# A change to a kernel

A Trainium2 kernel in raw Bass. Each change is traced through the code before it is run; then its result is given, and at the end why.

## The inputs

From the reference program:

~~~python
D_MODEL = 1024
BATCH = 1
SEQ = 512
DEPTH = 1
GRID_W = 64
CTX_LEN = 256
N_MIX_GROUPS = 4
D_GROUP = D_MODEL // N_MIX_GROUPS
D_MIX = N_MIX_GROUPS * D_GROUP
A_HEADS = 4
A_QK = 32
A_V = D_GROUP // A_HEADS
Q_BLOCK = 128
ROPE_BASE = 10000.0
B_HEADS = 4
B_DIM = D_GROUP // B_HEADS
WIN_R = 8
WIN_C = 16
POOL_SIZES = (2, 4, 8, 16)
POOL_CH = D_GROUP // len(POOL_SIZES)
HY_CH = D_GROUP
HY_ORDER = 2
HY_SHORT = 3
HY_BANDS = 16
HY_EMB = 1 + 2 * HY_BANDS
HY_HIDDEN = 64
HY_SIN_FREQ = 1.0
HY_MIN_DECAY = math.log(1e-2) / 1.5
HY_MAX_DECAY = math.log(1e-2) / 0.3
D_IN = 2 * A_HEADS * 2 * A_QK + A_HEADS * A_V + 3 * B_HEADS * B_DIM + D_GROUP + (HY_ORDER + 1) * HY_CH
N_EXPERTS = 16
N_EXPERT_GROUPS = 4
TOPK_GROUPS = 1
TOP_K = 2
D_EXPERT = 512
EPS = 1e-6
F32 = jnp.float32
ATTN_HEADS = 8
KV_HEADS = 2
Q_PER_KV = ATTN_HEADS // KV_HEADS
HEAD_DIM = 64
D_ATTN = ATTN_HEADS * HEAD_DIM
D_KV = KV_HEADS * HEAD_DIM
WINDOW = 128
BLOCK = 128
NUM_BUCKETS = 32
D_SSM = 512
def setup_inputs(seed=0):
    out = dict(first_inputs(seed))
    for name, value in second_inputs(seed + 1).items():
        if name != "x":
            out[name + "_2"] = value
    return out
def setup_inputs(seed=0):
    import zlib
    import numpy as np
    out = dict(_drawn_inputs(seed))
    spreads = {}
    factors = {'a_lambda': 8.0,
     'b_rpb': 8.0,
     'norm_gain_2': 8.0,
     'b_gate_2': 8.0,
     'attn_sink_2': 8.0,
     'rel_bias_table_2': 3.624,
     'ssm_a_re_2': 64.0,
     'ssm_a_im_2': 47.6,
     'ssm_log_dt_2': 49.744,
     'ssm_b_re_2': 64.0,
     'ssm_b_im_2': 64.0,
     'ssm_c_re_2': 64.0,
     'ssm_c_im_2': 64.0,
     'b_glu_2': 39.57}
    for name, (base, spread) in spreads.items():
        noise = np.random.default_rng([zlib.crc32(name.encode()), seed]).standard_normal(out[name].shape)
        drawn = base * np.exp(spread * noise) if base else spread * noise
        out[name] = jnp.asarray(drawn.astype(out[name].dtype))
    for name, factor in factors.items():
        out[name] = (out[name] * factor).astype(out[name].dtype)
    return out
~~~

## The kernel

This version passes the check below. Parts that the changes do not touch are left out, as marked.

~~~python
from contextlib import ExitStack
import math
import numpy as np
import concourse.bass as bass
from concourse import mybir
F32 = mybir.dt.float32
F32R = mybir.dt.float32r
ALU = mybir.AluOpType
ACT = mybir.ActivationFunctionType
AX_X = mybir.AxisListType.X
P = 128
D = 1024
KD = D // P
T = 512
C = 256
TC = T + C
QT = T // P
KT = TC // P
EPS = 1e-6
SLAB = 4096
# ... lines 21 to 36 left out
EXPERTS, EGROUPS, PER_GROUP = 16, 4, 4
DE = 512
PICKS = 2
OVER_MAX = (PICKS * T - 1) // P
# ... lines 41 to 70 left out
N_BEFORE_MOE = 19
N_BEFORE_OUT = 17
SLOT_OF = [slot for _, slot in SLABS_FIRST] + [1, 2, 0, 1, 2] + [2, 1, 0, 2]
SECOND_CONV = [("u_tr", 1)] + [("fwd", 1, f) for f in range(QT)] + [("inv", 1, c) for c in range(2)]
CONV_AT = {1: 0, 3: 1, 6: 2, 9: 3, 11: 4, 15: 5}
def turns(a, n):
    if a != "b":
        yield from [("s", 0, c) for c in range(2 if a == "a" else 1)]
    for i in range(n + 1):
        ahead, behind = i + 1 < n and not (a == "b" and i == 0), i >= 1
# ... lines 81 to 104 left out
        key = SECOND_CONV[turn[1]]
# ... lines 106 to 131 left out
class Units:
# ... lines 133 to 138 left out
        for n, (key, engine) in enumerate(units):
# ... lines 140 to 143 left out
    def slot(self, key):
        return self.at[key] % PSLOTS
# ... lines 146 to 152 left out
GQ = GP // Q_SSM
CH = 16
STEP = 8
NCH = T // STEP
# ... lines 157 to 178 left out
def enumerate_rounds(n):
    for turn in turns("g", n):
# ... lines 181 to 185 left out
            yield 2 * n - 2, None
        if kind == "o":
            yield 2 * i + 3, None
        elif turn == ("s", 1, 0):
# ... lines 190 to 196 stand in the diff
    for i, turn in enumerate_rounds(n):
        u += [unit_of("g", turn)] if turn else [((kind, q, *j), "act") for kind, q, *j in ssm_units(i)]
    u += [(("glu", 0), "act"), (("glu", 1), "act")]
    u += [(("ba", j), "dve") for j in range(4)]
    u += [(("bs", j), "dve") for j in range(4)]
    u += [(("o2", j), "dve") for j in range(4)]
    u += [(("n5",), "dve")]
    return u
LATE = [(name, j) for name in ("ba", "bs", "o2") for j in range(4)]
def two_blocks(nc, xT_d, ctxT_d, slabs_d, vec_d, row_d, small_d, tab_d, bias_b_d, moe_d, g_bias_d, ssm_B_d,
               ssm_C_d, u_scr, y_scr, token_list, stream_rows, y_rows, prep_scr, gate_scr, zs_scr, out_d):
    U = Units(units_of_block_one() + units_after_moe())
    slab_at = {k: n for n, k in enumerate(SLABS)}
    with ExitStack() as ctx:
        twin = {}
        def sb(name, shape):
            start = nc.sbuf_base
            whole = ctx.enter_context(nc.sbuf_tensor(name, shape, F32))
            if name in ("hT", "ring", "arena"):
                twin[name] = nc.alloc_sbuf_tensor_at(name + "_r", shape, F32R, offset=start)
            return whole
        def sem(name):
# ... lines 219 to 224 stand in the diff
        row = sb("row", [P, ROW["f_b3"][0]])
        ident = sb("ident", [P, P])
        ones = sb("ones", [P, P])
        mod = sb("mod", [P, 48, 2])
        ada_sel = sb("ada_sel", [P, 2])
        gain1 = sb("gain1", [P, 8, 2])
        gain2 = sb("gain2", [P, 8])
        rstd = sb("rstd", [P, TC])
        fnorm = sb("fnorm", [P, 4])
        lam = sb("lam", [P, 8])
        stat = sb("stat", [P, 8, 8])
        tie_t = sb("tie_t", [P, 2, 4, 4])
        o_root = sb("o_root", [P, QT * HEADS])
        post = sb("post", [P, 2, 256])
        router_w = sb("router_w", [P, KD, EXPERTS])
# ... lines 240 to 242 left out
        def region(start, shape):
            n = int(np.prod(shape))
            assert start + n <= arena.shape[1], (start, shape)
            names = "abcd"[:len(shape)]
            flat = arena[:, start:start + n]
            if len(shape) == 1:
                return flat
            return flat.rearrange(f"p ({' '.join(names)}) -> p {' '.join(names)}",
                                  **{c: s for c, s in zip(names, shape)})
        R_FWD, R_INV, R_KS, R_HY, R_QKV = 0, 4096, 8192, 12288, 12288 + 6160
# ... lines 253 to 263 left out
        sq = region(R_HY, [KD, TC])
# ... lines 265 to 323 left out
        moe_w_hi = [region(8192, [SLAB]), region(22720, [SLAB]), region(0, [SLAB])]
        moe_w_lo = [region(18000, [SLAB]), hT_flat[:, 0:SLAB], region(4096, [SLAB])]
# ... lines 326 to 387 left out
        in_hi = [ssm_W.rearrange("p a b c -> p (a b c)")[:, KD * P * n:KD * P * n + KD * P].rearrange("p (k c) -> p k c", k=KD)
# ... lines 389 to 400 left out
        sq2 = region(0, [KD, T])
        def U_g(g):
            return hT[:, g // 4, T + NCH * (g % 4):T + NCH * (g % 4) + NCH]
        def rounded(x):
            return bass.AP(twin[x.tensor.name], x.offset, x.ap)
        def as_float(x):
            return rounded(x).bitcast(F32)
        def split_weights(n):
            if n < N_GATE:
                half = gate_half(n // 2).rearrange("p (k c) -> p k c", k=KD)
                return half[:, :, P * (n % 2):P * (n % 2) + P]
# ... lines 412 to 417 left out
        def gate_half(m):
            at_ = 2048 * ((m + 1) % 2)
            return ring[:, 2, at_:at_ + 2048]
# ... lines 421 to 426 stand in the diff
            w = slab(("in2", j))[:, 0:KD * cols].rearrange("p (k c) -> p k c", k=KD)
            return w[:, :, P * (n % 4):P * (n % 4) + P]
        def in2_chunk_done(eng, n):
# ... lines 430 to 440 left out
        def V(name, lo=0, hi=None):
            a, b = VEC[name]
            return vec[:, a + lo:(b if hi is None else a + hi)]
# ... lines 444 to 446 left out
        s_filled = sem("s_filled")
        s_act_read = sem("s_act_read")
        s_dve_read = sem("s_dve_read")
# ... lines 450 to 474 left out
        s_sq = sem("s_sq")
# ... lines 476 to 487 left out
        s_mean = sem("s_mean")
# ... lines 489 to 512 left out
        s_moe_hi = [sem(f"s_moe_hi{j}") for j in range(3)]
        s_moe_lo = [sem(f"s_moe_lo{j}") for j in range(3)]
        s_w1x = sem("s_w1x")
# ... lines 516 to 520 left out
        s_moe_y = sem("s_moe_y")
        s_y_act = sem("s_y_act")
        s_rows = sem("s_rows")
        s_back = [sem(f"s_back{t}") for t in range(QT)]
# ... lines 525 to 530 stand in the diff
        s_prep_pb, s_prep_ca, s_prep_ed = sem("s_prep_pb"), sem("s_prep_ca"), sem("s_prep_ed")
        s_out_pb, s_out_ca, s_out_ed = sem("s_out_pb"), sem("s_out_ca"), sem("s_out_ed")
        s_ed = sem("s_ed")
        s_uperm = sem("s_uperm")
# ... lines 535 to 559 left out
        s_moe_w = [sem(f"s_moe_w{j}") for j in range(3)]
# ... lines 561 to 568 left out
        def bank(key, half):
            return PS[:, 2 * U.slot(key) + half, :]
# ... lines 571 to 573 left out
        def banks_free(eng, key):
            was = U.before(key)
            if was is not None:
                eng.wait_ge(s_act_read if U.by[was] == "act" else s_dve_read, U.released[was])
        def read(eng, key):
            eng.wait_ge(s_act_read if U.by[key] == "act" else s_dve_read, U.released[key])
        def filled(eng, key):
            eng.wait_ge(s_filled, U.full(key))
# ... lines 582 to 593 left out
        def _(sp):
            sp.dma_start(vec[:], vec_d).then_inc(s_small, 16)
            sp.dma_start(row[:], row_d[:, 0:ROW["f_b3"][0]]).then_inc(s_small, 16)
            sp.dma_start(ident[:], small_d["ident"]).then_inc(s_small, 16)
# ... lines 598 to 602 left out
            def load(n):
                key = SLABS[n]
                slot = SLOT_OF[n]
                earlier = [m for m in range(n) if SLOT_OF[m] == slot]
                if earlier and not N_BEFORE_OUT <= n < N_BEFORE_MOE + RING:
                    filled(sp, last_unit[SLABS[earlier[-1]]])
                cols = slice(0, 2048) if key == ("in2", 4) else slice(0, SLAB)
                sp.dma_start(ring[:, slot, cols], slabs_d[n, :, cols]).then_inc(s_slab[slot], 16)
            def load_gate(m):
# ... lines 612 to 615 left out
                cols = slice(2048 * (m % 2), 2048 * (m % 2) + 2048)
# ... lines 617 to 627 left out
            sp.dma_start(xT[:], xT_d).then_inc(s_x, 16)
            sp.dma_start(hT[:, :, T:TC], ctxT_d).then_inc(s_x, 16)
# ... lines 630 to 646 left out
            def stack(to, of, parts):
                for h in range(2):
                    for c in range(2):
                        rows = slice(64 * h + 32 * c, 64 * h + 32 * c + 32)
                        for b in parts:
                            sp.dma_start(as_float(to[32 * b:32 * b + 32, 2 * h + c:2 * h + c + 5:4]),
                                         as_float(of[rows])).then_inc(s_stack, 16)
# ... lines 654 to 661 left out
            sp.dma_start(y_rows[P * EXPERTS:], tab_d["no_token"].rearrange("(a b) c -> a (b c)", b=D)[0:1]
                         .broadcast_to([P * OVER_MAX, D])).then_inc(s_y_clear, 16)
# ... lines 664 to 686 left out
            for n in range(3):
                sp.dma_start(ring[:, n], moe_d[n]).then_inc(s_moe_w[n], 16)
# ... lines 689 to 691 left out
            tiles = sp.value_load(tiles_i[0:1, 0:1], min_val=0, max_val=OVER_MAX) + EXPERTS
            def expert_of(j):
                return sp.value_load(expert_i[0:1, bass.ds(j, 1)], min_val=0, max_val=EXPERTS - 1)
            def load_w1_w3(j):
                e = expert_of(j)
                sp.wait_ge(s_moe_lo[0], 2 * j)
                sp.dma_start(ring[:, 0], moe_d[bass.ds(3 * e, 1)].rearrange("a p c -> p (a c)")).then_inc(s_moe_w[0], 16)
                sp.wait_ge(s_moe_lo[1], 2 * j)
                sp.dma_start(ring[:, 1], moe_d[bass.ds(3 * e + 1, 1)].rearrange("a p c -> p (a c)")).then_inc(s_moe_w[1], 16)
            def load_w2(j):
                e = expert_of(j)
                sp.wait_ge(s_moe_lo[2], 2 * j)
                sp.dma_start(ring[:, 2], moe_d[bass.ds(3 * e + 2, 1)].rearrange("a p c -> p (a c)")).then_inc(s_moe_w[2], 16)
            load_w1_w3(1)
# ... lines 706 to 715 stand in the diff
            sp.dma_start(u_scr.rearrange("(q p) n -> p q n", p=P), u_perm).then_inc(s_uscr, 16)
            sp.wait_ge(s_uscr, 16)
            for s in range(STEP):
# ... lines 719 to 721 left out
            def load_bias(pair):
                if pair:
                    sp.wait_ge(s_gmax, QT * pair)
                else:
                    filled(sp, ("n4",))
# ... lines 727 to 769 left out
            for k in range(KD):
                sp.wait_ge(s_final, k + 1)
                sp.dma_start(out_d[:, k], hT[:, k, 0:T]).then_inc(s_out, 16)
            sp.wait_ge(s_out, 16 * KD)
        @block.gpsimd
        def _(pool):
            nc.gpsimd.memset(ones[:], 1.0).then_inc(s_const, 1)
# ... lines 777 to 789 left out
            def load_bc(q):
                cols = slice(CH * GQ * q, CH * GQ * (q + 1))
                pool.dma_start(prep_B.rearrange("p a b c d -> p a b (c d)"), ssm_B_d[:, :, :, cols]).then_inc(s_bc, 16)
# ... lines 793 to 846 left out
            tiles = pool.value_load(tiles_i[0:1, 0:1], min_val=0, max_val=OVER_MAX) + EXPERTS
# ... lines 848 to 912 left out
        def _(act):
            steps = [0]
            def then(ins):
                steps[0] += 1
                ins.then_inc(s_act, 1)
                act.wait_ge(s_act, steps[0])
# ... lines 919 to 933 left out
            def root(job, x):
                act.wait_ge(s_mean, job)
                nc.scalar.activation(x, x, ACT.Sqrt).then_inc(s_root, 1)
# ... lines 937 to 1030 left out
            for a in ("a", "b"):
                base = 0 if a == "a" else 2 * n
                for turn in turns(a, n):
# ... lines 1034 to 1051 left out
                    elif turn[0] == "t":
# ... lines 1053 to 1057 left out
                        nc.scalar.activation(probT_a if a == "a" else probT_b, both(key)[:, 0:TC], ACT.Copy).then_inc(s_act_read, 1)
# ... lines 1059 to 1064 left out
                    elif turn[0] == "ot_a":
                        filled(act, key)
                        nc.scalar.activation(mixT[:, 0:2], both(key).rearrange("p (a b) -> p a b", a=2),
                                             ACT.Copy).then_inc(s_act_read, 1)
# ... lines 1069 to 1079 left out
            for k in range(KD):
                act.wait_ge(s_x1, k + 1)
                nc.scalar.activation(sq[:, k, 0:T], xT[:, k], ACT.Square).then_inc(s_sq, 1)
# ... lines 1083 to 1092 left out
            tiles = act.value_load(tiles_i[0:1, 0:1], min_val=0, max_val=OVER_MAX) + EXPERTS
            act.wait_ge(s_y_clear, 16)
            def moe_high(n, j, again=True):
                act.wait_ge(s_moe_w[n], 16 * j + 16)
                if again:
                    act.wait_ge((s_w1x, s_w3x, s_moe_y)[n], j)
                for c in range(2):
                    cols = slice(2048 * c, 2048 * c + 2048)
                    nc.scalar.activation(rounded(moe_w_hi[n][:, cols]), ring[:, n, cols], ACT.Copy).then_inc(s_moe_hi[n], 1)
            def moe_y_out(j, first=False):
# ... lines 1103 to 1107 left out
                nc.scalar.activation(y_tile, PS[:, 6:8, :].rearrange("p a b -> p (a b)"), ACT.Copy).then_inc(s_y_act, 1)
                act.wait_ge(s_y_act, j + 1)
                act.dma_start(y_rows[bass.ds(P * j, P), :], y_tile).then_inc(s_rows, 16)
            def gT_high(j):
                act.wait_ge(s_moe_gtr, j + 1)
                nc.scalar.activation(rounded(moe_gT_hi.rearrange("p a b -> p (a b)")), PS[:, 4, :],
                                     ACT.Copy).then_inc(s_moe_gT_hi, 1)
            def moe_tile(j, behind):
# ... lines 1116 to 1118 left out
                nc.scalar.activation(rounded(taken_hi.rearrange("p a b -> p (a b)")),
                                     PS[:, 2:4, :].rearrange("p a b -> p (a b)"), ACT.Copy).then_inc(s_taken_hi, 1)
                moe_high(0, j, behind >= 1)
                if behind >= 2:
                    moe_y_out(j - 2)
                moe_high(1, j, behind >= 1)
                act.wait_ge(s_w1x, j + 1)
                if behind >= 1:
                    act.wait_ge(s_moe_g, j)
                nc.scalar.activation(moe_s, PS[:, 0, :], ACT.Silu).then_inc(s_silu_m, 1)
                if behind >= 1:
                    gT_high(j - 1)
                    if behind == 1:
                        act.wait_ge(s_rows, 16)
                    moe_high(2, j - 1, behind >= 2)
            moe_tile(0, 0)
# ... lines 1135 to 1143 stand in the diff
                    return
                slab_here(act, ("in2", n // 4))
# ... lines 1146 to 1159 stand in the diff
            def in2_unit(key):
                if key[0] == "q":
                    copy_unit(key, q_g[:, 2 * key[1]:2 * key[1] + 2], two(key), B_SCALE)
                elif key[0] == "kv":
                    filled(act, key)
                    nc.scalar.activation(v_T, bank(key, 1), ACT.Copy)
                    nc.scalar.activation(k_g[:, 0], bank(key, 0), ACT.Copy)
                    nc.scalar.activation(k_g[0:64, 1], bank(key, 0)[64:128], ACT.Copy)
                    nc.scalar.activation(k_g[64:128, 1], bank(key, 0)[0:64], ACT.Copy).then_inc(s_act_read, 1)
# ... lines 1169 to 1182 left out
            def high(n):
# ... lines 1184 to 1193 left out
                nc.scalar.activation(rounded(w_hi[:, n % 2, 0:w.shape[1]]), w, ACT.Copy).then_inc(s_w_hi, 1)
            def gate_raw(n):
# ... lines 1196 to 1199 left out
                nc.scalar.activation(gate_stage[:, c], bank(key, 0), ACT.Identity,
                                     bias=V("b_gate", KD * c + m, KD * c + m + 1)).then_inc(s_act_read, 1)
# ... lines 1202 to 1204 left out
            def z_high(c):
# ... lines 1206 to 1209 left out
                nc.scalar.activation(rounded(z_hi[c]), z_a[:, c], ACT.Copy).then_inc(s_z_hi, 1)
# ... lines 1211 to 1239 left out
            for round_, turn in enumerate_rounds(n):
# ... lines 1241 to 1258 left out
                cols = P * len(window(i % QT))
# ... lines 1260 to 1269 left out
                elif turn[0] == "t":
# ... lines 1271 to 1273 left out
                    nc.scalar.activation(g_probT[:, :, 0:cols], two(key, cols), ACT.Copy).then_inc(s_act_read, 1)
# ... lines 1275 to 1292 left out
            for c in range(4):
                act.wait_ge(s_ssm_out, c + 1)
                nc.scalar.activation(rounded(u_hi[:, c]), u_y[:, c], ACT.Copy).then_inc(s_u_hi, 1)
# ... lines 1296 to 1302 left out
            def merged_high(m):
                act.wait_ge(s_merged, m + 1)
                nc.scalar.activation(rounded(merged_hi[:, m]), merged[:, m], ACT.Copy).then_inc(s_m_hi, 1)
# ... lines 1306 to 1311 left out
            merged_high(KD - 1)
            for n in range(N_GATE + 10 + KD, N_SPLIT):
                high(n)
# ... lines 1315 to 1321 stand in the diff
            def then(ins):
                steps[0] += 1
                ins.then_inc(s_dve, 1)
                dve.wait_ge(s_dve, steps[0])
            dve.wait_ge(s_small, 64)
            for j in range(2):
# ... lines 1328 to 1333 left out
                nc.vector.tensor_scalar(arg, bank(key, 0)[0:64, :], V(name)[0:64], None,
                                        ALU.add).then_inc(s_dve_read, 1)
# ... lines 1336 to 1343 left out
            def ada(j):
# ... lines 1345 to 1347 left out
                nc.vector.tensor_tensor(mod[:, a:b], bank(key, 0)[:, 0:8].rearrange("p (a b) -> p a b", b=2),
                                        V("ada_b", a, b)[:, :, None].broadcast_to([P, b - a, 2]),
                                        ALU.add).then_inc(s_dve_read, 1)
            ada(0)
            dve.wait_ge(s_decay_in, 32)
            for t in range(QT):
                key = ("f3", t)
                filled(dve, key)
                nc.vector.tensor_tensor(filt[:, t].rearrange("p a b c -> p (a b c)"), both(key),
                                        f_b3.rearrange("p a b c -> p (a b c)"), ALU.add).then_inc(s_dve_read, 1)
                read(dve, key)
                dve.sem_inc(s_filt_raw, 1)
# ... lines 1360 to 1363 left out
            for t in range(QT):
# ... lines 1365 to 1367 left out
                nc.vector.tensor_tensor(even_odd[:, 1, t], filt[:, t, :, 0], filt[:, t, :, 1],
                                        ALU.subtract).then_inc(s_eo, 1)
# ... lines 1370 to 1377 left out
            nc.vector.tensor_scalar(fnorm[:], bank(key, 0)[:, 0:8:2], EPS, None, ALU.add).then_inc(s_dve_read, 1)
            read(dve, key)
            dve.sem_inc(s_mean, 1)
# ... lines 1381 to 1383 left out
            def norm(key, n):
                filled(dve, key)
                nc.vector.tensor_scalar(rstd[:, 0:n], both(key)[:, 0:n], 1.0 / D, EPS, ALU.mult,
                                        ALU.add).then_inc(s_dve_read, 1)
                read(dve, key)
                dve.sem_inc(s_mean, 1)
            def inverse(job, x):
                dve.wait_ge(s_root, job)
                then(nc.vector.reciprocal(x, x))
# ... lines 1393 to 1407 left out
            def prep_params():
# ... lines 1409 to 1441 left out
                for j in range(1, STEP):
                    a, nx = asc[:, :, j], asc[:, :, j + 1]
# ... lines 1444 to 1513 left out
            def prep_ed(q):
# ... lines 1515 to 1519 left out
                for m in (1, 2, 4, 8, 16, 32):
                    a, nx = prep_E[:, :, :, 0:m], prep_E[:, :, :, m:2 * m]
# ... lines 1522 to 1796 left out
            nc.vector.scalar_tensor_tensor(out=rk_slot, in0=rk_c, scalar=-float(P), in1=rank_of, op0=ALU.mult,
                                           op1=ALU.add).then_inc(s_dve_read, 1)
# ... lines 1799 to 1816 left out
            dve.sem_inc(s_route, 1)
# ... lines 1818 to 1821 left out
            dve.sem_inc(s_route, 1)
            tiles = dve.value_load(tiles_i[0:1, 0:1], min_val=0, max_val=OVER_MAX) + EXPERTS
            def moe_low(n, j):
                for c in range(2):
                    cols = slice(2048 * c, 2048 * c + 2048)
                    dve.wait_ge(s_moe_hi[n], 2 * j + c + 1)
                    nc.vector.tensor_tensor(rounded(moe_w_lo[n][:, cols]), ring[:, n, cols], as_float(moe_w_hi[n][:, cols]),
                                            ALU.subtract).then_inc(s_moe_lo[n], 1)
            def gT_low(j):
                dve.wait_ge(s_moe_gT_hi, j + 1)
                flat = "p a b -> p (a b)"
                nc.vector.tensor_tensor(rounded(moe_gT_lo.rearrange(flat)), PS[:, 4, :], as_float(moe_gT_hi.rearrange(flat)),
                                        ALU.subtract).then_inc(s_moe_gT_lo, 1)
            def moe_tile(j, behind):
                dve.wait_ge(s_taken_hi, j + 1)
                flat = "p a b -> p (a b)"
                nc.vector.tensor_tensor(rounded(taken_lo.rearrange(flat)), PS[:, 2:4, :].rearrange(flat),
                                        as_float(taken_hi.rearrange(flat)), ALU.subtract).then_inc(s_taken_lo, 1)
                moe_low(0, j)
                moe_low(1, j)
                if behind >= 1:
                    gT_low(j - 1)
                    moe_low(2, j - 1)
                dve.wait_ge(s_silu_m, j + 1)
                dve.wait_ge(s_w3x, j + 1)
# ... lines 1847 to 1857 stand in the diff
                nc.vector.scalar_tensor_tensor(out=moe_y[:, t], in0=moe_hi[:, t], scalar=rk_at[:, 2, 1, t:t + 1],
                                               in1=moe_y[:, t], op0=ALU.mult, op1=ALU.add).then_inc(s_moe_sum, 1)
            for j in range(4):
                key = ("y_tr", j)
                filled(dve, key)
                for c in range(2):
                    k = 2 * j + c
                    ins = nc.vector.scalar_tensor_tensor(out=xT[:, k], in0=bank(key, c), scalar=mod[:, 40 + k, 0:1],
                                                         in1=xT[:, k], op0=ALU.mult, op1=ALU.add)
                    if c:
                        ins.then_inc(s_dve_read, 1)
                        read(dve, key)
# ... lines 1870 to 1893 stand in the diff
                                        ALU.subtract).then_inc(s_h_lo, 1)
# ... lines 1895 to 1900 stand in the diff
                        nc.vector.tensor_copy(u_perm[:, c].rearrange("p (s k) -> p s k", s=STEP),
                                              u_T[:, c].rearrange("p (k s) -> p s k", s=STEP)).then_inc(s_uperm, 1)
            n = PAIRS * QT
            nc.vector.tensor_scalar(neg_sink, R("sink"), -1.0, None, ALU.mult).then_inc(s_neg_sink, 1)
            dve.wait_ge(s_neg_sink, 1)
            def g_max(i):
# ... lines 1907 to 1909 left out
                cols = P * len(w)
# ... lines 1911 to 1914 left out
                slot = U.slot(key)
# ... lines 1916 to 1923 left out
            def g_norm(i):
                cols = P * len(window(i % QT))
# ... lines 1926 to 1931 left out
                nc.vector.tensor_tensor(p, p, st[:, 4:6, None].broadcast_to([P, 2, cols]), ALU.mult).then_inc(s_gprob, 1)
            def g_out(i):
# ... lines 1934 to 1939 left out
                nc.vector.tensor_tensor(dst, bank(key, 0)[:, 0:P], dst, ALU.mult).then_inc(s_dve_read, 1)
# ... lines 1941 to 2031 left out
            def branch_a(j):
                key = ("ba", j)
                filled(dve, key)
                for c in range(2):
# ... lines 2036 to 2038 left out
                    if c:
                        ins.then_inc(s_dve_read, 1)
                        read(dve, key)
                        dve.sem_inc(s_ba, 1)
# ... lines 2043 to 2050 left out
            for c in range(4):
                dve.wait_ge(s_u_hi, c + 1)
                nc.vector.tensor_tensor(rounded(u_y[:, c]), u_y[:, c], as_float(u_hi[:, c]), ALU.subtract).then_inc(s_u_lo, 1)
# ... lines 2054 to 2060 left out
            def merged_low(m):
                dve.wait_ge(s_m_hi, m + 1)
                nc.vector.tensor_tensor(rounded(merged[:, m]), merged[:, m], as_float(merged_hi[:, m]), ALU.subtract).then_inc(s_m_lo, 1)
            for j in range(4):
# ... lines 2065 to 2068 left out
                for c in range(2):
# ... lines 2070 to 2072 left out
                    if c:
                        ins.then_inc(s_dve_read, 1)
# ... lines 2075 to 2083 left out
            for j in range(4):
# ... lines 2085 to 2089 left out
                for c in range(2):
                    k = 2 * j + c
                    ins = nc.vector.tensor_tensor(xT[:, k], bank(key, c), xT[:, k], ALU.add)
                    if c:
                        ins.then_inc(s_dve_read, 1)
                        read(dve, key)
                        dve.sem_inc(s_x3, 1)
# ... lines 2097 to 2103 stand in the diff
        @block.tensor
        def _(pe):
            def start_unit(key):
                assert key == U.order[units_done[0]], (key, U.order[units_done[0]])
                units_done[0] += 1
                banks_free(pe, key)
            units_done = [0]
            def products(out, pairs, last=False):
                for n, (lhsT, rhs) in enumerate(pairs):
                    ins = nc.tensor.matmul(out, lhsT, rhs, start=(n == 0), stop=(n == len(pairs) - 1))
                if last:
                    ins.then_inc(s_filled, 1)
                return ins
            def ada(j):
# ... lines 2118 to 2128 left out
                ins.then_inc(s_filled, 1)
            def ada_tr(j):
# ... lines 2131 to 2135 left out
                ins.then_inc(s_filled, 1)
# ... lines 2137 to 2148 left out
            for t in range(QT):
                key = ("f3", t)
                start_unit(key)
                for o in range(2):
                    products(bank(key, o), [(f_small[:, 1, P * t:P * t + P], f_w[:, 128 + 512 * o:640 + 512 * o])],
                             last=(o == 1))
# ... lines 2155 to 2162 left out
            def spectra(f):
                key = ("spec", f)
                start_unit(key)
                for cs in range(2):
                    products(bank(key, cs), [(fwd[:, cs, t, P * f:P * f + P],
                                              even_odd[:, cs, t].rearrange("p a b -> p (a b)")) for t in range(QT)],
                             last=(cs == 1))
# ... lines 2170 to 2175 left out
            for j in range(4):
                o, c = j // 2, j % 2
                products(bank(key, 0)[:, 2 * j:2 * j + 2],
                         [(filt[:, t, o, d, P * c:P * c + P], ones[:, 0:2]) for t in range(QT) for d in range(2)],
                         last=(j == 3))
# ... lines 2181 to 2191 left out
            def chunk(w, col, ctx_cols, out, last, first_time=False):
                cols = slice(T, TC) if ctx_cols else slice(0, T)
# ... lines 2194 to 2206 left out
            def tokens(name, w, col, parts=range(2)):
                for j in parts:
                    key = (name, j)
                    start_unit(key)
                    tiles = range(4 * j, min(4 * j + 4, KT))
                    for t in tiles:
                        products(both(key)[:, 256 * (t % 4):256 * (t % 4) + 256],
                                 [(hT[:, k, P * t:P * t + P], w[:, k, col:col + 256]) for k in range(KD)],
                                 last=(t == tiles[-1]))
# ... lines 2216 to 2280 left out
            def inverse(o, c):
                key = ("inv", o, c)
                start_unit(key)
                pe.wait_ge(s_spec, QT * (o + 1))
                products(bank(key, 0), [(hy_Y[:, f, cs, P * c:P * c + P], inv[:, cs, f])
                                        for cs in range(2) for f in range(QT)], last=True)
# ... lines 2287 to 2296 left out
            def scores(a, i, c):
# ... lines 2298 to 2306 left out
                cols = slice(P * qt, P * qt + P)
# ... lines 2308 to 2324 left out
            for a in ("a", "b"):
                for turn in turns(a, n):
# ... lines 2327 to 2351 left out
                    elif turn[0] == "ot_a":
# ... lines 2353 to 2358 left out
                        ins.then_inc(s_filled, 1)
# ... lines 2360 to 2381 left out
            for k in range(KD):
                pe.wait_ge(s_sq, 2 * KD + k + 1)
                ins = nc.tensor.matmul(bank(key, 0), ones[:], sq[:, k, 0:T], start=(k == 0), stop=(k == KD - 1))
            ins.then_inc(s_filled, 1)
# ... lines 2386 to 2392 left out
            for t in range(QT):
# ... lines 2394 to 2397 left out
                ins.then_inc(s_filled, 1)
# ... lines 2399 to 2410 left out
            tiles = pe.value_load(tiles_i[0:1, 0:1], min_val=0, max_val=OVER_MAX) + EXPERTS
            w1, w3 = (moe_w_lo[n].rearrange("p (k c) -> p k c", k=KD) for n in range(2))
            w2 = moe_w_lo[2].rearrange("p (k c) -> p k c", k=DE // P)
            w1_hi, w3_hi = (moe_w_hi[n].rearrange("p (k c) -> p k c", k=KD) for n in range(2))
            w2_hi = moe_w_hi[2].rearrange("p (k c) -> p k c", k=DE // P)
            def transpose_taken():
                for k in range(KD):
                    ins = nc.tensor.transpose(PS[:, 2 + k // 4, P * (k % 4):P * (k % 4) + P], taken[:, P * k:P * k + P],
                                              ident[:])
                ins.then_inc(s_taken_tr, 1)
            def three(out, x_hi, x_lo, w_hi_, w_lo_, first, last):
                nc.tensor.matmul(out, rounded(x_hi), rounded(w_hi_), start=first, stop=False)
                nc.tensor.matmul(out, rounded(x_lo), rounded(w_hi_), start=False, stop=False)
                return nc.tensor.matmul(out, rounded(x_hi), rounded(w_lo_), start=False, stop=last)
            def expert_in(n, j, w, w_hi_):
                for k in range(KD):
                    if k % 4 == 0:
                        pe.wait_ge(s_moe_lo[n], 2 * j + k // 4 + 1)
                    ins = three(PS[:, n, :], taken_hi[:, k], taken_lo[:, k], w_hi_[:, k], w[:, k], k == 0, k == KD - 1)
                return ins
            def transpose_g(j):
                pe.wait_ge(s_moe_g, j + 1)
# ... lines 2433 to 2439 stand in the diff
                for k in range(DE // P):
                    if k % 2 == 0:
                        pe.wait_ge(s_moe_lo[2], 2 * j + k // 2 + 1)
                    for c in range(2):
                        cols = slice(512 * c, 512 * c + 512)
                        ins = three(PS[:, 6 + c, :], moe_gT_hi[:, k], moe_gT_lo[:, k], w2_hi[:, k, cols], w2[:, k, cols],
                                    k == 0, k == DE // P - 1)
                ins.then_inc(s_moe_y, 1)
            def moe_tile(j, behind):
                pe.wait_ge(s_taken_lo, j + 1)
                if behind >= 1:
                    pe.wait_ge(s_silu_m, j)
                expert_in(0, j, w1, w1_hi).then_inc(s_w1x, 1)
                if behind >= 1:
# ... lines 2454 to 2456 left out
                if behind >= 1:
                    pe.wait_ge(s_moe_g, j)
                expert_in(1, j, w3, w3_hi).then_inc(s_w3x, 1)
                if behind >= 1:
                    expert_out(j - 1, behind >= 2)
            pe.wait_ge(s_taken, 16)
            transpose_taken()
            moe_tile(0, 0)
            moe_tile(1, 1)
# ... lines 2466 to 2472 stand in the diff
            for t in range(QT):
                pe.wait_ge(s_moe_sum, t + 1)
                for k in range(KD):
                    ins = nc.tensor.transpose(bank(("y_tr", k // 2), k % 2)[:, P * t:P * t + P],
                                              moe_y[:, t, P * k:P * k + P], ident[:])
                    if t == QT - 1 and k % 2:
                        ins.then_inc(s_filled, 1)
            def square_sums(key, x, first):
                start_unit(key)
                for k in range(KD):
# ... lines 2483 to 2490 stand in the diff
                for k in range(KD):
                    pe.wait_ge(s_h_hi, k + 1)
                    for c in range(2):
                        nc.tensor.matmul(bank(key, c), rounded(in_hi[c][:, k]), rounded(h_hi[:, k]), start=(k == 0), stop=False)
                pe.wait_ge(s_in_lo, 2)
                for c in range(2):
                    w = in2_weights(c)
                    for k in range(KD):
                        nc.tensor.matmul(bank(key, c), rounded(w[:, k]), rounded(h_hi[:, k]), start=False, stop=False)
                for k in range(KD):
                    pe.wait_ge(s_h_lo, k + 1)
                    for c in range(2):
                        ins = nc.tensor.matmul(bank(key, c), rounded(in_hi[c][:, k]), rounded(hT[:, k, 0:T]),
                                               start=False, stop=(k == KD - 1))
                        if k == KD - 1:
                            ins.then_inc(s_filled if c else s_in_chunk, 1)
            def in2_unit(i):
                key = IN2_UNITS[i]
                start_unit(key)
                for c in range(2):
                    n = 2 * i + c
                    pe.wait_ge(s_in_lo, n + 1)
# ... lines 2513 to 2518 left out
                    ins.then_inc(s_filled if c else s_in_chunk, 1)
            first_in2(IN2_UNITS[0])
            for i in range(1, len(IN2_UNITS)):
                in2_unit(i)
                if IN2_UNITS[i] == ("u", 0):
# ... lines 2524 to 2528 left out
                    ins.then_inc(s_filled, 1)
            def ssm_wt(q, r):
# ... lines 2531 to 2536 left out
                ins.then_inc(s_filled, 1)
            def ssm_kern(q, j):
# ... lines 2539 to 2557 left out
                ins.then_inc(s_filled, 1)
# ... lines 2559 to 2571 left out
            def ssm_sy(q):
# ... lines 2573 to 2577 left out
                for gp in range(GQ):
                    cols = slice(NCH * gp, NCH * gp + NCH)
# ... lines 2580 to 2590 left out
            def three_passes(out, n, w, hi, lo, split=None):
                pe.wait_ge(s_w_lo, n + 1)
                last = w.shape[1] - 1
# ... lines 2594 to 2602 left out
            def gate(n):
# ... lines 2604 to 2607 left out
                three_passes(bank(key, 0), n, split_weights(n), [h_hi[:, k] for k in range(KD)], hT[:, :, 0:T]
                             ).then_inc(s_filled, 1)
# ... lines 2610 to 2623 left out
            for round_, turn in enumerate_rounds(n):
# ... lines 2625 to 2634 left out
                elif turn[0] == "t":
# ... lines 2636 to 2641 left out
                    ins.then_inc(s_filled, 1)
                else:
# ... lines 2644 to 2650 left out
                    ins.then_inc(s_filled, 1)
            def late(name, j):
# ... lines 2653 to 2657 left out
                for c in range(2):
                    n = N_GATE + 2 * LATE.index(key) + c
                    three_passes(bank(key, c), n, split_weights(n), hi, lo, split if j == c == 0 else None
                                 ).then_inc(s_filled if c else s_chunk, 1)
            for j in range(2):
# ... lines 2663 to 2667 left out
                for c in range(2):
                    at = 256 * j + P * c
                    products(bank(key, c), [(w_glu[:, k, at:at + P], u_y[:, k]) for k in range(4)], last=(c == 1))
            for j in range(4):
                late("ba", j)
            for j in range(4):
# ... lines 2674 to 2680 stand in the diff
    ang = np.concatenate([(t // GRID_W).astype(np.float32)[:, None] * inv_freq,
                          (t % GRID_W).astype(np.float32)[:, None] * inv_freq], axis=-1)
    ang = ang.astype(np.float32).astype(np.float64)
    feature = np.arange(P) % 16
# ... lines 2685 to 2738 left out
def expert_slabs(a):
    w1, w3, w2 = a["moe_w1"][0], a["moe_w3"][0], a["moe_w2"][0]
# ... lines 2741 to 2778 left out
    key = np.arange(GRID_W)
# ... lines 2780 to 2832 left out
~~~

## The check

Each version is built for the chip and then run in the instruction-level simulator with its race detector on. The run must end, and the outputs must be finite and agree with the reference within bounds. A version can fail by a data race, a semaphore race, a deadlock, NaN or inf, wrong values, a read of memory that it has not written, or a refusal by the build. The simulator fills memory that was never written with NaN and refuses most reads of bytes that still belong to an earlier tile.

## Change 1, to the kernel above

~~~diff
--- before.py
+++ after.py
@@ -190,7 +190,7 @@
             yield 1, None
 def units_after_moe():
     u = [(("y_tr", j), "dve") for j in range(4)]
-    u += [(("n3",), "dve"), (("n4",), "dve")]
+    u += [(("n3", 0), "dve"), (("n3", 1), "dve"), (("n4",), "dve"), (("nx",), "dve")]
     u += [(("q", 0), "act"), (("q", 1), "act"), (("kv",), "act"), (("u", 0), "act"), (("v_tr",), "act"), (("u", 1), "act")]
     u += [(("za", 0), "act"), (("za", 1), "act"), (("zs", 0), "act"), (("zs", 1), "act")]
     n = PAIRS * QT
@@ -219,6 +219,7 @@
             return ctx.enter_context(nc.semaphore(name))
         PS = ctx.enter_context(nc.psum_tensor("PS", [P, 2 * PSLOTS, 512], F32))
         xT = sb("xT", [P, KD, T])
+        gsq, gain4, nst = sb("gsq", [P, KD, 2]), sb("gain4", [P, KD]), sb("nst", [P, 2, QT])
         hT = sb("hT", [P, KD, TC])
         ring = sb("ring", [P, RING, SLAB])
         vec = sb("vec", [P, NVEC])
@@ -421,6 +422,7 @@
         N_SPLIT = N_GATE + 3 * KD
         IN2_UNITS = [("q", 0), ("q", 1), ("kv",), ("u", 0), ("u", 1), ("za", 0), ("za", 1), ("zs", 0), ("zs", 1)]
         N_IN2 = 2 * len(IN2_UNITS)
+        diag = region(8 * T, [2, QT, P])
         def in2_weights(n):
             j = n // 4
             cols = 256 if j == 4 else 512
@@ -525,6 +527,7 @@
         s_moe_sum = sem("s_moe_sum")
         s_x2 = sem("s_x2")
         s_h2 = sem("s_h2")
+        s_gsq, s_diag = sem("s_gsq"), sem("s_diag")
         s_in_hi, s_in_lo, s_in_chunk = sem("s_in_hi"), sem("s_in_lo"), sem("s_in_chunk")
         s_ssm_e = sem("s_ssm_e")
         s_ssm_a = sem("s_ssm_a")
@@ -706,10 +709,17 @@
             with sp.Fori(2, tiles) as j:
                 load_w1_w3(j)
                 load_w2(j - 1)
-            load_w2(tiles - 1)
+            last = expert_of(tiles - 1)
+            sp.wait_ge(s_moe_lo[0], 2 * tiles)
+            sp.dma_start(ring[:, 0], moe_d[bass.ds(3 * last + 2, 1)].rearrange("a p c -> p (a c)")).then_inc(s_moe_w[0], 16)
+            sp.wait_ge(s_moe_lo[1], 2 * tiles)
+            load(N_BEFORE_MOE)
+            sp.wait_ge(s_moe_lo[2], 2 * tiles - 2)
+            load(N_BEFORE_MOE + 1)
+            sp.wait_ge(s_moe_lo[2], 2 * tiles)
+            load(N_BEFORE_MOE + 2)
             sp.wait_ge(s_moe_y, tiles)
-            sp.wait_ge(s_back[QT - 1], 16 * PICKS)
-            for n in range(N_BEFORE_MOE, N_BEFORE_MOE + 5):
+            for n in range(N_BEFORE_MOE + 3, N_BEFORE_MOE + 5):
                 load(n)
             load_gate(0)
             sp.wait_ge(s_uperm, 4)
@@ -1135,9 +1145,13 @@
             moe_tile(1, 1)
             with act.Fori(2, tiles) as j:
                 moe_tile(j, 2)
+            act.wait_ge(s_moe_w[0], 16 * tiles + 16)
+            act.wait_ge(s_w1x, tiles)
+            for c in range(2):
+                cols = slice(2048 * c, 2048 * c + 2048)
+                nc.scalar.activation(rounded(moe_w_hi[0][:, cols]), ring[:, 0, cols], ACT.Copy).then_inc(s_moe_hi[2], 1)
             moe_y_out(tiles - 2)
             gT_high(tiles - 1)
-            moe_high(2, tiles - 1)
             moe_y_out(tiles - 1)
             def in2_high(n):
                 if n >= N_IN2:
@@ -1146,14 +1160,12 @@
                 if n >= 3:
                     in2_chunk_done(act, n - 3)
                 nc.scalar.activation(rounded(in_hi[n % 3]), in2_weights(n), ACT.Copy).then_inc(s_in_hi, 1)
-            for j, key in enumerate((("n3",), ("n4",))):
-                for k in range(KD):
-                    act.wait_ge(s_x2, KD * j + k + 1)
-                    nc.scalar.activation(sq[:, k, 0:T], xT[:, k], ACT.Square).then_inc(s_sq, 1)
-                root(5 + j, rstd[:, 0:T])
-                if j == 0:
-                    for n in range(3):
-                        in2_high(n)
+            for n in range(3):
+                in2_high(n)
+            for k in range(KD):
+                act.wait_ge(s_x2, k + 1)
+                nc.scalar.activation(sq[:, k, 0:T], xT[:, k], ACT.Square).then_inc(s_sq, 1)
+            root(5, nst[:])
             for k in range(KD):
                 act.wait_ge(s_h2, k + 1)
                 nc.scalar.activation(rounded(h_hi[:, k]), hT[:, k, 0:T], ACT.Copy).then_inc(s_h_hi, 1)
@@ -1315,7 +1327,7 @@
             for k in range(KD):
                 act.wait_ge(s_x3, k + 1)
                 nc.scalar.activation(sq2[:, k], xT[:, k], ACT.Square).then_inc(s_sq, 1)
-            root(7, rstd[:, 0:T])
+            root(6, rstd[:, 0:T])
         @block.vector
         def _(dve):
             steps = [0]
@@ -1847,11 +1859,26 @@
                 if behind >= 1:
                     dve.wait_ge(s_moe_gtr, j)
                 nc.vector.tensor_tensor(moe_g, moe_s, PS[:, 1, :], ALU.mult).then_inc(s_moe_g, 1)
+            nc.vector.memset(gsq[:, :, 0:1], 1.0).then_inc(s_gsq, 1)
+            nc.vector.tensor_tensor(gsq[:, :, 1], V("final_g"), V("final_g"), ALU.mult).then_inc(s_gsq, 1)
+            nc.vector.tensor_tensor(gain4[:], V("final_g"), V("norm_gain"), ALU.mult).then_inc(s_gsq, 1)
             moe_tile(0, 0)
             with dve.Fori(1, tiles) as j:
                 moe_tile(j, 1)
+            for c in range(2):
+                cols = slice(2048 * c, 2048 * c + 2048)
+                dve.wait_ge(s_moe_hi[2], 2 * (tiles - 1) + c + 1)
+                nc.vector.tensor_tensor(rounded(moe_w_lo[0][:, cols]), ring[:, 0, cols], as_float(moe_w_hi[0][:, cols]),
+                                        ALU.subtract).then_inc(s_moe_lo[2], 1)
             gT_low(tiles - 1)
-            moe_low(2, tiles - 1)
+            def in2_low(n):
+                if n >= N_IN2:
+                    return
+                dve.wait_ge(s_in_hi, n + 1)
+                w = in2_weights(n)
+                nc.vector.tensor_tensor(rounded(w), w, as_float(in_hi[n % 3]), ALU.subtract).then_inc(s_in_lo, 1)
+            for n in range(3):
+                in2_low(n)
             for t in range(QT):
                 dve.wait_ge(s_back[t], 32)
                 then(nc.vector.tensor_scalar(moe_y[:, t], moe_y[:, t], rk_at[:, 2, 0, t:t + 1], None, ALU.mult))
@@ -1870,24 +1897,39 @@
                         dve.sem_inc(s_x2, 1)
                     else:
                         ins.then_inc(s_x2, 1)
-            norm(("n3",), T)
-            inverse(5, rstd[:, 0:T])
+            for half in range(2):
+                key, tiles_of = ("n3", half), slice(2 * half, 2 * half + 2)
+                filled(dve, key)
+                sums = PS[:, 2 * U.slot(key):2 * U.slot(key) + 2, 0:2]
+                then(nc.vector.tensor_scalar(nst[:, 1, tiles_of], sums[:, :, 0], 1.0 / D, EPS, ALU.mult, ALU.add))
+                nc.vector.scalar_tensor_tensor(out=nst[:, 0, tiles_of], in0=nst[:, 1, tiles_of], scalar=EPS * D,
+                                               in1=sums[:, :, 1], op0=ALU.mult, op1=ALU.add).then_inc(s_dve_read, 1)
+                read(dve, key)
+            nc.vector.tensor_scalar(nst[:, 0], nst[:, 0], 1.0 / D, None, ALU.mult).then_inc(s_mean, 1)
+            inverse(5, nst[:])
+            for n in range(2):
+                nc.vector.tensor_tensor(diag[:, n], ident[:, None, :].broadcast_to([P, QT, P]),
+                                        nst[:, n, :, None].broadcast_to([P, QT, P]), ALU.mult).then_inc(s_diag, 1)
+            dve.wait_ge(s_gsq, 3)
+            filled(dve, ("n4",))
             for k in range(KD):
-                nc.vector.scalar_tensor_tensor(out=xT[:, k], in0=xT[:, k], scalar=V("final_g", k, k + 1),
-                                               in1=rstd[:, 0:T], op0=ALU.mult, op1=ALU.mult).then_inc(s_x2, 1)
-            def in2_low(n):
-                if n >= N_IN2:
-                    return
-                dve.wait_ge(s_in_hi, n + 1)
-                w = in2_weights(n)
-                nc.vector.tensor_tensor(rounded(w), w, as_float(in_hi[n % 3]), ALU.subtract).then_inc(s_in_lo, 1)
-            for n in range(3):
-                in2_low(n)
-            norm(("n4",), T)
-            inverse(6, rstd[:, 0:T])
-            for k in range(KD):
-                nc.vector.scalar_tensor_tensor(out=hT[:, k, 0:T], in0=xT[:, k], scalar=V("norm_gain", k, k + 1),
-                                               in1=rstd[:, 0:T], op0=ALU.mult, op1=ALU.mult).then_inc(s_h2, 1)
+                ins = nc.vector.scalar_tensor_tensor(out=hT[:, k, 0:T], in0=xT[:, k], scalar=gain4[:, k:k + 1],
+                                                     in1=bank(("n4",), 0), op0=ALU.mult, op1=ALU.mult)
+                if k == KD - 1:
+                    ins.then_inc(s_dve_read, 1)
+                    read(dve, ("n4",))
+                    dve.sem_inc(s_h2, 1)
+                else:
+                    ins.then_inc(s_h2, 1)
+            def normed_x():
+                filled(dve, ("nx",))
+                for k in range(KD):
+                    ins = nc.vector.scalar_tensor_tensor(out=xT[:, k], in0=xT[:, k], scalar=V("final_g", k, k + 1),
+                                                         in1=bank(("nx",), 0), op0=ALU.mult, op1=ALU.mult)
+                    if k == KD - 1:
+                        ins.then_inc(s_dve_read, 1)
+                    else:
+                        then(ins)
             for k in range(KD):
                 dve.wait_ge(s_h_hi, k + 1)
                 nc.vector.tensor_tensor(rounded(hT[:, k, 0:T]), hT[:, k, 0:T], as_float(h_hi[:, k]),
@@ -1895,6 +1937,8 @@
             for i, key in enumerate(IN2_UNITS):
                 in2_low(2 * i + 3)
                 in2_low(2 * i + 4)
+                if i == 0:
+                    normed_x()
                 if key[0] == "u":
                     read(dve, key)
                     for c in range(2 * key[1], 2 * key[1] + 2):
@@ -2097,7 +2141,7 @@
                     else:
                         ins.then_inc(s_x3, 1)
             norm(("n5",), T)
-            inverse(7, rstd[:, 0:T])
+            inverse(6, rstd[:, 0:T])
             for k in range(KD):
                 nc.vector.scalar_tensor_tensor(out=hT[:, k, 0:T], in0=xT[:, k], scalar=V("final_gain", k, k + 1),
                                                in1=rstd[:, 0:T], op0=ALU.mult, op1=ALU.mult).then_inc(s_final, 1)
@@ -2433,7 +2477,7 @@
                 for k in range(DE // P):
                     ins = nc.tensor.transpose(PS[:, 4, P * k:P * k + P], moe_g[:, P * k:P * k + P], ident[:])
                 ins.then_inc(s_moe_gtr, 1)
-            def expert_out(j, behind):
+            def expert_out(j, behind, w2=w2, w2_hi=w2_hi):
                 pe.wait_ge(s_moe_gT_lo, j + 1)
                 if behind:
                     pe.wait_ge(s_y_act, j)
@@ -2466,7 +2510,8 @@
             with pe.Fori(2, tiles) as j:
                 moe_tile(j, 2)
             transpose_g(tiles - 1)
-            expert_out(tiles - 1, True)
+            w2_last, w2_last_hi = (x.rearrange("p (k c) -> p k c", k=DE // P) for x in (moe_w_lo[0], moe_w_hi[0]))
+            expert_out(tiles - 1, True, w2_last, w2_last_hi)
             pe.wait_ge(s_y_act, tiles)
             for j in range(4):
                 start_unit(("y_tr", j))
@@ -2483,8 +2528,20 @@
                     pe.wait_ge(s_sq, first + k + 1)
                     ins = nc.tensor.matmul(bank(key, 0), ones[:], x[:, k, 0:T], start=(k == 0), stop=(k == KD - 1))
                 ins.then_inc(s_filled, 1)
-            square_sums(("n3",), sq, 3 * KD)
-            square_sums(("n4",), sq, 4 * KD)
+            for half in range(2):
+                start_unit(("n3", half))
+            pe.wait_ge(s_gsq, 2)
+            for k in range(KD):
+                pe.wait_ge(s_sq, 3 * KD + k + 1)
+                for t in range(QT):
+                    ins = nc.tensor.matmul(bank(("n3", t // 2), t % 2)[:, 0:2], sq[:, k, P * t:P * t + P], gsq[:, k],
+                                           start=(k == 0), stop=(k == KD - 1))
+                    if k == KD - 1 and t % 2:
+                        ins.then_inc(s_filled, 1)
+            for n, key in enumerate((("n4",), ("nx",))):
+                start_unit(key)
+                pe.wait_ge(s_diag, n + 1)
+                products(bank(key, 0), [(ones[:], diag[:, n].rearrange("p a b -> p (a b)"))], last=True)
             def first_in2(key):
                 start_unit(key)
                 pe.wait_ge(s_in_hi, 2)
@@ -2674,7 +2731,7 @@
                 late("bs", j)
             for j in range(4):
                 late("o2", j)
-            square_sums(("n5",), sq2, 5 * KD)
+            square_sums(("n5",), sq2, 4 * KD)
 def shape_tables():
     t = np.arange(T)
     inv_freq = 10000.0 ** (-np.arange(QKD // 4, dtype=np.float32) / np.float32(QKD // 4))
~~~

### Trace

1. Hunks in order.
- Units: `("n3",)` becomes `("n3", 0)`, `("n3", 1)`; `("nx",)` is added after `("n4",)`.
- SBUF: `gsq`, `gain4`, `nst` are added between `xT` and `hT`. Arena view: `diag = region(8 * T, [2, QT, P])`, columns 4096..5119.
- Semaphores `s_gsq`, `s_diag`.
- SP: the last expert's w2 goes to ring slot 0 on `s_moe_w[0]`; three in2 slabs load earlier; the wait on `s_back[QT - 1]` goes.
- ACT: the last w2 high half goes to `moe_w_hi[0]`; three `in2_high` move ahead of the squares; one squares pass remains, with `root(5, nst[:])`, and the last root becomes 6.
- DVE: `gsq` and `gain4` set up; last w2 low half into `moe_w_lo[0]`; `in2_low` moved up; token-major statistics, `diag`, `hT` written from `n4`, and `normed_x` in the in2 loop.
- PE: `expert_out` takes w2 views; `n3` products with `gsq`; `n4` and `nx` from `diag`; the last square sums start at `4 * KD`.

2. Does the last w2 DMA overwrite w1 in ring slot 0? SP waits `sp.wait_ge(s_moe_lo[0], 2 * tiles)`. `moe_low(0, j)` adds 2 for j = 0..tiles-1, so the value is reached when DVE finishes w1 of the last tile, and DVE itself waited for ACT's copies. Slot 0 has then no reader. `s_moe_w[0]` receives 16 initially, 16 for j = 1, and 16 for each j = 2..tiles-1: 16*tiles. The extra load makes 16*tiles+16, which is what ACT awaits. The earlier load has landed before this one issues, so the two increments cannot be mixed.

3. The hi and lo buffers: ACT waits `s_w1x >= tiles`, so PE has finished reading `moe_w_hi[0]` and `moe_w_lo[0]` for the last tile. DVE writes `moe_w_lo[0]` only after `s_moe_hi[2] >= 2*(tiles-1)+c+1`, which follows that wait. `moe_high(2, j-1)` ran for tiles 0..tiles-2, giving 2*(tiles-1); the new pair continues the count. `s_moe_lo[2]` goes likewise to 2*tiles. PE's `expert_out(tiles - 1, ...)` awaits 2*(tiles-1)+1 and +2, one half of 2048 columns each, holding two k blocks of 1024. Calls inside `moe_tile` take the default `w2`, defined above. This closes.

4. Ring slots of the early loads: `SLOT_OF` continues `[1, 2, 0, 1, 2]` at index `N_BEFORE_MOE` if `SLABS_FIRST` has 19 entries, which fits `N_BEFORE_MOE = 19`. Load 19 goes to slot 1 after `s_moe_lo[1] >= 2*tiles`; load 20 to slot 2 after `s_moe_lo[2] >= 2*tiles-2`, the end of tile tiles-2's w2, the last that slot 2 holds; load 21 to slot 0 after 2*tiles. Each matches the last reader. Loads 19..21 skip the `filled` wait, since 19..21 < `N_BEFORE_MOE + RING` = 22 or below.
Was the `s_back` wait protecting the ring? In the old code it allowed loads while DVE still multiplied `moe_y` and PE transposed it, so `moe_y` cannot lie in the ring. It guarded no ring reader that the printed lines show.

5. Is there a cycle at the end of the experts? SP needs DVE's `moe_low(0)` and `moe_low(1)` of the last tile, inside the loop. ACT needs that load and `s_w1x`, then `moe_y_out(tiles - 2)` needs PE's `expert_out(tiles-2)`, which depends on `gT_low(tiles-2)` and `moe_low(2, tiles-2)`, both in DVE's loop. Then `gT_high(tiles-1)` follows PE's `transpose_g`; DVE's `gT_low` follows; PE finishes; ACT's `moe_y_out(tiles-1)` passes. ACT then needs slab 19, which SP issues before any wait on `s_moe_y`. DVE's `in2_low(0..2)` needs only those ACT copies. Chunks 0..2 are all in slab 0. No cycle.

6. Unit accounting. Eight consecutive units: y_tr 0..3, n3 0, n3 1, n4, nx. With four slots, n3 0 follows y_tr 0, nx follows y_tr 3, and u 0 follows nx. PE starts them in exactly the list's order, so the assertion holds. Each new unit gets one `s_filled` (n3: t = 1 and t = 3 at the last k) and one `s_dve_read`.
Does u 0 hang on nx? `normed_x` runs at i = 0 after `in2_low(4)`, which needs `in2_high(4)`, which needs chunk 1, the end of q 0. q 0 takes n3 0's slot, already read. DVE therefore reaches `normed_x` before u 0 is needed.

7. n3 products: `lhsT` is [128, 128 tokens], `rhs` `gsq[:, k]` is [128, 2], output [128, 2]. Four accumulations are open at once, but each has its own bank (`bank(("n3", t // 2), t % 2)`), so no start flag clears another's bits; the Trainium skill's PSUM page limits that clearing to the bank written. PE waits `s_gsq >= 2`; the memset and the square are the first two increments on DVE, so both columns of `gsq` exist. `s_sq` waits at 3*KD+k+1 match the eight remaining squares, and n5 at 4*KD matches the rest.

8. Values: `nst[:, 1]` = S1/D + EPS = a; `nst[:, 0]` = (EPS*D*a + S2)/D = S2/D + EPS*a, S2 being the sum of x² g². The two norms chained give 1/sqrt(a) * 1/sqrt(S2/(D*a) + EPS) = 1/sqrt(S2/D + EPS*a). That agrees. `diag[p, n, t, c]` is ident[p,c]*nst[p,n,t]; ones times it puts nst[c,n,t] in column 128t+c on every partition. n = 0 serves `n4` with `gain4 = final_g * norm_gain`; n = 1 serves `nx` with `final_g`. Correct.

9. DVE ordering: `nst[:, 1]` is written under `then`; `nst[:, 0]` is followed by `read`; the 1/D multiply signals `s_mean`, ACT's root 5 signals `s_root`, `inverse` waits. `scalar_tensor_tensor` has one PSUM input (`sums` or the bank). The job count: four earlier, 5 here, 6 for n5, and both engines were renumbered. `gain4` is covered by `dve.wait_ge(s_gsq, 3)`. For `hT`, only the eighth write uses `s_dve_read`, then `sem_inc(s_h2)` after `read`, so `s_h2` reaches 8 in order. `normed_x` overwrites `xT` after DVE has waited, in `read(dve, ("n4",))`, for the last instruction of the hT pass; ACT's squares of `xT` were finished before n3 filled.

10. `diag` overlap: columns 4096..5119 lie in `moe_w_lo[2]`, whose PE reads ended before `s_moe_y` reached tiles. `sq` starts at 12288. `sq2` is 0..4095. Could `load_bias(0)`, gated by `filled(sp, ("n4",))`, overwrite `diag[:, 1]` before nx? SP reaches it after `s_uperm >= 4`, hence after u units that PE starts behind nx. Closed. `h_hi` is written from `s_h2`, possibly beside nx; its region is left out, so no fault is shown.

11. `in2_high(0..2)` now writes `in_hi`, partly in `ssm_W`, while the last `y_tile` DMA and the `s_back` gathers may be in flight. The old code wrote it after the y sums. The regions of `ssm_W`, `moe_y`, `moe_hi` and `y_tile` are left out. The old code wrote it before ACT refilled `sq` for n4, and PE read it after that, so it does not lie in `sq`. Nothing printed shows an overlap, and nothing rules one out.

12. `sq` reaches 18175 and `moe_w_lo[0]` starts at 18000, so the last w2 shares 176 columns with `sq[:, 7]`. ACT's squares need `s_x2`, which follows y_tr, which PE starts after its last expert. Ordered. The new SBUF tensors take 64+32+32 = 128 bytes per partition, a small growth that keeps `hT` at a shift of 128 bytes.

13. Counts, slots, values and waits all agree. The riskiest new access is the early `in_hi` write: its address lines are left out, and it stays a possible race. For the reused `moe_w_hi[0]`, `act.wait_ge(s_w1x, tiles)` closes it. The forecast is a pass, with a data race as the main alternative.

Verdict before the run: it passes the check (chance of passing: 71 in 100).

### Result

The version passed the check. It also gave the right result on a Trainium2 chip.

## Why change 1 passed

A near version failed with a data race:

~~~text
RaceCondition: Single-core race (core 0)
WRITE(ring) without proper synchronization with prior op READ(ring) which is Activation instruction #379, but this WRITE is only synchronized with Activation instructions through #376. The current op is SDMA packets on HWDGE queue of SP (qSPDynamicHW) engines 0,1,2,3,4,5,6,7,8,9,10,11,12,13,14,15 (#129 on engine 0).
Prior Instruction I-1314 : ACT Activation wait:S[s_moe_y]>=R[Activation_tmp_1280] out=[dt.float32r@arena_r_51_set:[[28208, 128], [1, 2048]]] in=[dt.float32@ring_set+8192:[[12288, 128], [1, 2048]], 0, 1, 0] func=ActivationFunctionType.Copy  update:S[s_moe_hi2]++1
[cut]
~~~

From that version to this one (the hunks that bear on the fault; 3 others are left out):

~~~diff
--- before.py
+++ after.py
@@ -715,4 +715,5 @@
             sp.wait_ge(s_moe_lo[1], 2 * tiles)
             load(N_BEFORE_MOE)
+            sp.wait_ge(s_moe_lo[2], 2 * tiles - 2)
             load(N_BEFORE_MOE + 1)
             sp.wait_ge(s_moe_lo[2], 2 * tiles)
~~~

The place that could most easily break is ring slot 2. After the change SP refills it with an in2 slab while the expert phase is still ending, and ACT and DVE have only just read that slot for the w2 of tile tiles-2.

SP's earlier wait, `sp.wait_ge(s_moe_lo[1], 2 * tiles)`, does not cover those reads: on DVE `moe_low(1, j)` comes before `moe_low(2, j - 1)`, so the count for slot 1 can be full while slot 2 is still being copied. The line that covers it is `sp.wait_ge(s_moe_lo[2], 2 * tiles - 2)`. DVE raises `s_moe_lo[2]` only after waiting for `s_moe_hi[2]`, so at 2 * tiles - 2 both ACT's and DVE's reads of the slot are over.

The near version lacks exactly that line before `load(N_BEFORE_MOE + 1)`. Its message names a DMA on SP's queue writing `ring`, unordered with an ACT Copy whose input starts at `ring_set+8192`, the first column of slot 2 at 4096 columns a slot, and which updates `s_moe_hi2`. That is `moe_high(2, j - 1)`. The rule comes from the code and the message: a slot is refilled only after a wait that implies its last reader's completion.

The trace in hindsight. The forecast was right. Step 4 decided it: "load 20 to slot 2 after `s_moe_lo[2] >= 2*tiles-2`, the end of tile tiles-2's w2, the last that slot 2 holds". That is the line the near version lacked. Step 4's slot mapping read `SLABS_FIRST` as having 19 entries and steps 10 and 11 left regions open; those lines are left out. The pass settles for the simulator that the early `in_hi` write and `h_hi` beside `nx` meet no race, and the chip run gave the right result. Step 13 called the `in_hi` write riskiest, where the near run points to slot 2. Step 6 says "With four slots", while the printed lines give only `PSLOTS`; eight banks at two a unit support four.

To carry over. When loads into a shared ring are moved earlier, check for each slot that the wait before the load implies the completion of that slot's own last readers, since a full count for one slot does not cover reads of another slot that come after it in the engine's order.
